# A change to a kernel

A Trainium2 kernel in raw Bass. Each change is traced through the code before it is run; then its result is given, and at the end why.

## The inputs

From the reference program:

~~~python
D_MODEL = 1024
BATCH = 1
SEQ = 512
DEPTH = 1
N_MIXERS = 2
POOL_EXPAND = 2
D_POOL = POOL_EXPAND * D_MODEL
POOL_WINDOWS = (2, 4, 8, 16)
N_POOL_GROUPS = len(POOL_WINDOWS)
POOL_GROUP = D_POOL // N_POOL_GROUPS
HEAD_DIM = 64
N_HEADS = D_MODEL // HEAD_DIM
N_KV = 4
HPG = N_HEADS // N_KV
D_ATT = N_HEADS * HEAD_DIM
D_KV = N_KV * HEAD_DIM
N_BRANCH = 3
CMP_BLOCK = 32
CMP_STRIDE = 16
CMP_HIDDEN = 4 * HEAD_DIM
SEL_BLOCK = 64
SEL_TOPN = 8
WINDOW = 256
Q_BLOCK = 64
NSA_SPLITS = (D_ATT, D_KV, D_KV, D_KV, D_KV, D_KV, D_KV, D_ATT, N_BRANCH * N_HEADS)
NSA_VALUE_SLOTS = (2, 4, 6)
D_NSA_IN = sum(NSA_SPLITS)
N_POOL_LAYERS = (DEPTH + N_MIXERS - 1) // N_MIXERS
N_NSA_LAYERS = DEPTH // N_MIXERS
DN_ALPHA = (2.0 * DEPTH) ** 0.25
DN_BETA = (8.0 * DEPTH) ** -0.25
LN_EPS = 1e-5
NEG_INF = -1e30
FORCE_SCORE = 1e9
CHUNK = 64
MIX_WIDTH = D_MODEL
CONV_W = MIX_WIDTH // 2
LRU_W = MIX_WIDTH - CONV_W
N_CONV_HEADS = 8
N_LRU_HEADS = 8
CONV_HD = CONV_W // N_CONV_HEADS
def setup_inputs(seed=0):
    out = dict(first_inputs(seed))
    for name, value in second_inputs(seed + 1).items():
        if name != "x":
            out[name + "_2"] = value
    return out
def setup_inputs(seed=0):
    import zlib
    import numpy as np
    out = dict(_drawn_inputs(seed))
    spreads = {}
    factors = {'pool_scale': 8.0,
     'norm1_g_2': 5.534,
     'conv_b_b_2': 3.409,
     'b_r_2': 21.672,
     'b_i_2': 8.0,
     'gn_a_2': 52.439,
     'gn_b_2': 59.463,
     'norm2_g_2': 25.721,
     'final_g_2': 25.55}
    for name, (base, spread) in spreads.items():
        noise = np.random.default_rng([zlib.crc32(name.encode()), seed]).standard_normal(out[name].shape)
        drawn = base * np.exp(spread * noise) if base else spread * noise
        out[name] = __import__('jax').numpy.asarray(drawn.astype(out[name].dtype))
    for name, factor in factors.items():
        out[name] = (out[name] * factor).astype(out[name].dtype)
    return out
~~~

## The kernel

This version passes the check below. Parts that the changes do not touch are left out, as marked.

~~~python
import concourse.bass as bass
from concourse import mybir
from contextlib import ExitStack
P = 128
T = 512
NT = T // P
DM = 1024
KD = DM // P
WINDOWS = (2, 4, 8, 16)
NG = len(WINDOWS)
GC = 4
PAD = 16
NKP = NG * GC
ADA_W = 256
ADA_PER_G = 6
# ... lines 16 to 19 left out
NWO = 16
# ... lines 21 to 24 left out
HEADS = 8
TOPK = 16
NKEYS = 128
DKH = 64
RING = 8
EARLY = 3
STEPS = NT * HEADS
BATCH = 2
# ... lines 33 to 39 left out
def mixers_and_peer(nc, x, xT, par, ln_g, ln_b, w_in, w_grp, w_out, w_ada, b_ada, norm1, w_in2,
# ... lines 41 to 43 left out
    with ExitStack() as ctx:
        def sb(name, shape, dt=f32):
            return ctx.enter_context(nc.sbuf_tensor(name, shape, dt))
        def sem(name):
            return ctx.enter_context(nc.semaphore(name))
        XRES = (nc.sbuf_base + 31) // 32 * 32
        xres = sb("xres", [P, NT, DM])
        ada = sb("ada", [P, 6, DM])
        lnw = sb("lnw", [P, 2, DM])
        ident = sb("ident", [P, P])
# ... lines 54 to 58 left out
        stats = sb("stats", [P, 17])
# ... lines 60 to 64 left out
        def view(kb, n):
            at = int(kb * KB)
            return arena[:, at:at + n]
# ... lines 68 to 72 left out
        w_hl = parts("w_hl", 44, 2, DM)
        adaring = view(60, ADA_RING * KD * ADA_W).rearrange("p (r k f) -> p r k f", r=ADA_RING, k=KD)
        upad = view(76, GC * (PAD + T)).rearrange("p (c t) -> p c t", c=GC)
        wa = view(84.25, PAD + T)
        wb = view(86.3125, PAD + T)
        pooled = view(88.375, GC * T).rearrange("p (c t) -> p c t", c=GC)
        zs = view(96.375, GC * T).rearrange("p (c t) -> p c t", c=GC)
        wgrp = view(104.375, GC * T).rearrange("p (c d) -> p c d", c=GC)
# ... lines 81 to 84 left out
        adaacc = view(112.375, ADA_PER_G * ADA_W).rearrange("p (a f) -> p a f", a=ADA_PER_G)
        ntmp = view(118.375, DM)
        xT_s = view(124, KD * T).rearrange("p (k t) -> p k t", k=KD)
        yin = view(124, NKP * T).rearrange("p (c t) -> p c t", c=NKP)
        yin_hi = nc.alloc_sbuf_tensor_at("yin_hi", [P, NKP, T], f32r, offset=ARENA)
        yin_lo = nc.alloc_sbuf_tensor_at("yin_lo", [P, NKP, T], f32r, offset=ARENA + 124 * 1024)
        wres_hl = parts("wres_hl", 60, 4, DM)
        wres2_hl = parts("wres2_hl", 104.375, NRES - 4, DM)
        junk1 = view(92.25, DM)
        h1tmp = view(96.375, 2 * DM).rearrange("p (a f) -> p a f", a=2)
        h1T_hl = parts("h1T_hl", 0, KD, T)
        h1T = view(124, KD * T).rearrange("p (k t) -> p k t", k=KD)
        wout2 = view(60, KD * DM).rearrange("p (k f) -> p k f", k=KD)
        yT = view(92, 2 * NJ * T).rearrange("p (k t) -> p k t", k=2 * NJ)
        tmp = [view(108 + 2.015625 * i, T + 4) for i in range(15)]
        xrp, cx, rt, iu, den, aa, om, hh, gg, gcs, vp, ya, sqa, sqb, rn = tmp
        bdr = view(140, NJ * P).rearrange("p (j f) -> p j f", j=NJ)
        bdi = view(142, NJ * P).rearrange("p (j f) -> p j f", j=NJ)
        xtmp = view(128, DM)
        junk2 = view(151, DM)
        wq = view(0, KD * DM).rearrange("p (k f) -> p k f", k=KD)
# ... lines 106 to 112 stand in the diff
        rest = view(136, 2 * NKEYS)
        gate, dots, acts = (view(137 + 0.125 * i, 2 * TOPK).rearrange("p (e n) -> p e n", e=2) for i in range(3))
        idxf = view(137.5, TOPK)
# ... lines 116 to 123 stand in the diff
                i = n - (NIN + NWO - NRES)
                return wres_hl[:, i, :, :] if i < 4 else wres2_hl[:, i - 4, :, :]
            return w_hl[:, n % 2, :, :]
        def ada_sum(i):
            return ps[GC + i % GC][:, i // GC * ADA_W:(i // GC + 1) * ADA_W]
        topv = sb("topv", [P, 2, TOPK])
        topi = sb("topi", [P, 2, TOPK], u32)
        topf = sb("topf", [P, 2, TOPK])
        best = sb("best", [P, TOPK])
        bpos = sb("bpos", [P, TOPK], u32)
        ab = sb("ab", [P, TOPK, 2], u32)
        abf = sb("abf", [P, TOPK, 2])
        iota16 = sb("iota16", [P, TOPK])
        top1 = sb("top1", [P, 1])
        esum = sb("esum", [P, 1])
        idx = sb("idx", [P, 2, TOPK], u32)
        ps = [ctx.enter_context(nc.psum_tensor(f"ps{i}", [P, T], f32)) for i in range(8)]
# ... lines 141 to 150 left out
        bd_in, keys_in, wout2_in, wq_in, fing_in = map(sem, ("bd_in", "keys_in", "wout2_in", "wq_in", "fing_in"))
        consts = sem("consts")
        vconsts = sem("vconsts")
# ... lines 154 to 168 left out
        pads2 = sem("pads2")
        gates_mm = sem("gates_mm")
        norm_mm = sem("norm_mm")
        xr_copied, gg_ready, gc_copied, sig_ready, sq_ready = map(
            sem, ("xr_copied", "gg_ready", "gc_copied", "sig_ready", "sq_ready"))
        cx_ready, yb_ready, ya_ready, yT_ready = map(sem, ("cx_ready", "yb_ready", "ya_ready", "yT_ready"))
        v_ready = sem("v_ready")
        tanh_ready = sem("tanh_ready")
# ... lines 177 to 194 stand in the diff
        @block.sync
        def _(sp):
            def load_chunk(n):
                if n >= RAW:
                    sp.wait_ge(lo_ready, n - RAW + 1)
                if n < NIN:
                    src = w_in[n // 8, n % 8, :, :]
                elif n < NIN + NWO:
# ... lines 203 to 205 left out
                sp.dma_start(raw[:, n % RAW, :], src).then_inc(raw_arr[n % RAW], 16)
            def load_ada(b):
                if b >= ADA_RING:
                    sp.wait_ge(ada_used[b % ADA_RING], b // ADA_RING)
                sp.dma_start(adaring[:, b % ADA_RING, :, :].rearrange("p k f -> p (k f)"),
                             w_ada[b, :, :]).then_inc(ada_arr[b % ADA_RING], 16)
            def load_grp(g):
                if g:
                    sp.wait_ge(grp_mm, GC * g)
                sp.dma_start(wgrp.rearrange("p c d -> p (c d)"), w_grp[g, :, :]).then_inc(grp_arr, 16)
            for k in range(0, KD, 2):
                sp.dma_start(xT_s[:, k:k + 2, :], xT[k * P:(k + 2) * P, :].rearrange("(k p) t -> p k t", p=P)).then_inc(xT_in[k // 2], 16)
                if k == 0:
                    load_chunk(0)
                    sp.dma_start(pars[:, :], par).then_inc(par_in, 16)
# ... lines 221 to 224 left out
            for g in range(NG):
# ... lines 226 to 232 left out
                if g == 1:
                    sp.dma_start(lnw[:, 0, :], row_on_all(ln_g)).then_inc(ln_in, 16)
                    sp.dma_start(lnw[:, 1, :], row_on_all(ln_b)).then_inc(ln_in, 16)
                if g == 2:
                    sp.wait_ge(ada_added, 2 * ADA_PER_G + ADA_PER_G)
                    sp.dma_start(ntmp, row_on_all(norm2)).then_inc(ntmp_in, 16)
            for n in range(NIN, NIN + NWO + 2):
                load_chunk(n)
                if NIN + 4 <= n < NIN + 4 + NT:
                    t = n - NIN - 4
                    sp.wait_ge(grp_mm, NKP)
                    sp.dma_start(xres[:, t, :], x[t * P:(t + 1) * P, :]).then_inc(x_in, 16)
            sp.wait_ge(yout_mm, 2 * NT)
            sp.wait_ge(bd_zero, 2)
            for e in range(2):
                r = slice(64 * e, 64 * e + 64)
                sp.dma_start(bdr[r, :, r], w_r[e, :, :, :]).then_inc(bd_in, 16)
                sp.dma_start(bdi[r, :, r], w_i[e, :, :, :]).then_inc(bd_in, 16)
            sp.dma_start(keys.rearrange("p h n -> p (h n)"), keysT).then_inc(keys_in, 16)
            for n in range(NIN + NWO + 2, NIN + NWO + 5 * NJ):
                load_chunk(n)
                if n == NIN + NWO + 6:
                    sp.wait_ge(h1_tr, NT)
                    sp.dma_start(wout2.rearrange("p k f -> p (k f)"), w_out2).then_inc(wout2_in, 16)
            sp.wait_ge(w_mm, MM2 + 5 * NJ)
# ... lines 258 to 270 stand in the diff
            nc.gpsimd.memset(ones[:, :], 1.0).then_inc(consts, 1)
            nc.gpsimd.iota(iota16[:, :], pattern=[[1, TOPK]], base=0, channel_multiplier=0,
                           allow_small_or_imprecise_dtypes=True).then_inc(consts, 1)
            nc.gpsimd.iota(invcnt[:, :], pattern=[[1, PAD]], base=1, channel_multiplier=0,
                           allow_small_or_imprecise_dtypes=True).then_inc(consts, 1)
            pool.wait_ge(consts, 4)
            nc.gpsimd.affine_select(out=ident[:, :], in_=ident[:, :], compare_op=ALU.not_equal, fill=1.0,
                                    base=0, pattern=[[-1, P]], channel_multiplier=1).then_inc(consts, 1)
# ... lines 279 to 282 left out
            def ada_quarter(b, part):
                w = adaring[:, 1, :, :]
                if part == 0:
                    pool.wait_ge(ada_arr[1], 16 * (b // ADA_RING + 1))
                if part < 2:
                    k = slice(4 * part, 4 * part + 4)
                    nc.gpsimd.tensor_tensor(w[:, k, :], w[:, k, :],
                                            cact[:, k].unsqueeze(2).to_broadcast([P, 4, ADA_W]), ALU.mult)
                if part == 2:
                    pool.drain()
                    nc.gpsimd.tensor_tensor(w[:, 0:4, :], w[:, 0:4, :], w[:, 4:8, :], ALU.add)
                if part == 3:
                    pool.drain()
                    nc.gpsimd.tensor_tensor(w[:, 0:2, :], w[:, 0:2, :], w[:, 2:4, :], ALU.add)
# ... lines 297 to 299 left out
                    nc.gpsimd.tensor_tensor(adaacc[:, b % ADA_PER_G, :], w[:, 0, :], w[:, 1, :],
                                            ALU.add).then_inc(acc_ready[1], 1)
                    pool.wait_ge(acc_ready[1], 2 * (b // ADA_PER_G) + (b % ADA_PER_G) // 2 + 1)
                    pool.sem_inc(ada_used[1], 1)
            for n in range(NIN + NWO + 2):
# ... lines 305 to 307 left out
                if n < NIN:
                    b = ADA_PER_G * (n // 8)
                    for part in {0: (), 1: (0, 1)}.get(n, (n % 4,)):
                        ada_quarter(b + (1 if n % 8 < 4 else 3), part)
            for t in range(NT):
                for b in range(2):
                    pool.wait_ge(h1_hi, 4 * t + 2 * b + 2)
                    k, tok = slice(4 * b, 4 * b + 4), slice(t * P, (t + 1) * P)
                    nc.gpsimd.tensor_tensor(h1T_hl[:, k, 1, tok], h1T[:, k, tok],
                                            h1T_hl[:, k, 0, tok].bitcast(f32), ALU.subtract).then_inc(h1_lo, 1)
            pool.wait_ge(yout_mm, 2 * NT)
            nc.gpsimd.memset(bdr, 0.0).then_inc(bd_zero, 1)
            nc.gpsimd.memset(bdi, 0.0).then_inc(bd_zero, 1)
# ... lines 321 to 336 stand in the diff
            def split_mm(dst, lhs, rhs, first, final):
                mm(dst, lhsT=lhs[0], rhs=rhs[0], start=first, stop=False)
                mm(dst, lhsT=lhs[0], rhs=rhs[1], start=False, stop=False)
                return mm(dst, lhsT=lhs[1], rhs=rhs[0], start=False, stop=final)
            def chunk_mm(dst, w, x_hl, tok=slice(0, T), x_ready=None):
                for k in range(KD):
                    if x_ready is not None:
                        pe.wait_ge(x_ready, k + 1)
                    c = slice(k * P, (k + 1) * P)
                    last = split_mm(dst[:, tok], (w[:, 0, c], w[:, 1, c]), (x_hl[:, k, 0, tok], x_hl[:, k, 1, tok]),
                                    k == 0, k == KD - 1)
                if tok.stop == T:
                    last.then_inc(w_mm, 1)
            pe.sem_inc(yin_ready, GC)
            pe.sem_inc(z_ready, GC)
            pe.wait_ge(consts, 5)
            pe.wait_ge(vconsts, 1)
            pe.sem_inc(ada_added, ADA_PER_G)
            with pe.Fori(0, NG, 1) as g:
                for s in range(2 * GC):
# ... lines 357 to 362 left out
                    chunk_mm(ps[s], w_hl[:, s % 2, :, :], xT_hl, x_ready=x_lo if s == 0 else None)
                for d in range(GC):
                    for c in range(GC):
                        if d == 0:
                            pe.wait_ge(grp_lo, GC * g + c + 1)
                        f = slice(d * P, (d + 1) * P)
                        last = split_mm(ps[d][:, :], (wgrp_hi[:, c, f], wgrp_lo[:, c, f]),
                                        (pooled_hi[:, c, :], pooled_lo[:, c, :]), c == 0, c == GC - 1)
                    last.then_inc(grp_mm, 1)
                pe.wait_ge(acc_ready[0], 4 * g + 4)
                pe.wait_ge(acc_ready[1], 2 * g + 2)
                for i in range(ADA_PER_G):
                    pe.wait_ge(z_ready, GC * (g + 1) + i % GC + 1)
                    mm(ada_sum(i), lhsT=ones[:, :], rhs=adaacc[:, i, :], start=True, stop=True).then_inc(acc_mm, 1)
            def wout_mm(c, t, first, final):
                bank = ps[4 * (c // 8) + t]
                w = hl_of(NIN + c)
                for i in range(2):
                    k, f = 2 * (c % 8) + i, slice(i * T, (i + 1) * T)
                    tok = slice(t * P, (t + 1) * P)
                    last = split_mm(bank[:, :], (yin_hi[:, k, tok], yin_lo[:, k, tok]), (w[:, 0, f], w[:, 1, f]),
                                    first and i == 0, final and i == 1)
                return last
            for c in range(NWO - NRES):
# ... lines 387 to 390 left out
                for t in range(NT):
                    if c == 0:
                        pe.wait_ge(yin_ready, GC + NKP - NT + t + 1)
                    last = wout_mm(c, t, c % 8 == 0, c == 7)
                last.then_inc(w_mm, 1)
            for t in range(NT):
                for c in range(NWO - NRES, NWO):
                    if t == 0:
                        pe.wait_ge(lo_ready, NIN + c + 1)
                    last = wout_mm(c, t, False, c == NWO - 1)
                last.then_inc(yout_mm, 2)
            def transpose_h1(t):
                pe.wait_ge(h1_ready, t + 1)
                for k in range(KD):
                    bank = ps[t] if k < 4 else ps[4 + t]
                    last = nc.tensor.transpose(bank[:, (k % 4) * P:(k % 4 + 1) * P],
                                               h1tmp[:, t % 2, k * P:(k + 1) * P], ident[:, :])
                last.then_inc(h1_tr, 1)
# ... lines 409 to 422 left out
            pe.wait_ge(h1_lo, 2 * NT)
            read_by = {XR: xr_copied, GR: gg_ready, GCT: gc_copied, XA: v_ready, GB: ya_ready}
            for j in range(NJ):
                for s in range(5):
# ... lines 427 to 435 left out
                    if s == GR:
# ... lines 437 to 440 left out
                        mm(ps[5][:, :], lhsT=bdr[:, j, :], rhs=cx[:, 0:T], start=True, stop=True).then_inc(gates_mm, 1)
                        mm(ps[6][:, :], lhsT=bdi[:, j, :], rhs=cx[:, 0:T], start=True, stop=True).then_inc(gates_mm, 1)
            def wout2_mm(t, half, early):
                for n, k in enumerate(k for k in range(KD) if (k % NJ < NJ - 1) == early):
                    last = mm(ps[2 * t + half][:, :], lhsT=yT[:, k, t * P:(t + 1) * P],
                              rhs=wout2[:, k, half * T:(half + 1) * T], start=early and n == 0,
                              stop=not early and n == 1)
                if not early:
                    last.then_inc(y2_mm, 1)
# ... lines 450 to 464 left out
            def transpose_h2(src, bank):
                for k in range(KD):
                    last = nc.tensor.transpose(ps[bank + k // 4][:, (k % 4) * P:(k % 4 + 1) * P],
                                               src[:, k * P:(k + 1) * P], ident[:, :])
                last.then_inc(h2_tr, 1)
            def query(h, bank):
                for k in range(KD):
                    last = mm(ps[bank][:, 0:P], lhsT=wq[:, k, (h % HEADS) * P:(h % HEADS + 1) * P],
                              rhs=h2T[:, k, :], start=(k == 0), stop=(k == KD - 1))
                last.then_inc(q_mm, 1)
            def score(h, bank):
                for c in range(2):
                    r = slice(DKH * c, DKH * c + DKH)
                    last = mm(ps[bank + c][:, 0:NKEYS], lhsT=qT[r, h % 2, :], rhs=keys[r, h % HEADS, :],
                              start=True, stop=True)
                last.then_inc(score_mm, 1)
            pe.wait_ge(h2_ready, 1)
            transpose_h2(h2[:, 0, :], 0)
            pe.wait_ge(wq_in, 16)
            pe.wait_ge(keys_in, 16)
            pe.wait_ge(h2T_ready, 2)
            query(0, 0)
            query(1, 1)
            pe.wait_ge(q_copied, 1)
            score(0, 6)
            pe.sem_inc(slot_free, EARLY)
            wout2_mm(2, 0, True)
            pe.wait_ge(q_copied, 2)
            pe.wait_ge(y2_read, 2)
            score(1, 2)
            wout2_mm(2, 0, False)
            wout2_mm(2, 1, True)
            wout2_mm(2, 1, False)
            pe.wait_ge(score_ready, 2)
            for half in range(2):
                for early in (True, False):
                    wout2_mm(3, half, early)
# ... lines 502 to 533 stand in the diff
                act.wait_ge(raw_arr[n % RAW], 16 * (n // RAW + 1))
                if NIN + NWO - NRES <= n < NIN + NWO:
                    act.wait_ge(ada_added, ADA_PER_G + NADA)
                elif n >= 2:
                    act.wait_ge(w_mm, n - 1 - (NRES if n >= NIN + NWO else 0))
                nc.scalar.copy(hl_of(n)[:, 0, :], raw[:, n % RAW, :]).then_inc(hi_ready, 1)
            hi_part(0)
            for k in range(KD):
                act.wait_ge(xT_in[k // 2], 16)
                nc.scalar.copy(xT_hl[:, k, 0, :], xT_s[:, k, :]).then_inc(x_hi, 1)
# ... lines 544 to 547 left out
            nc.scalar.activation(lscr[:, 0, :], lscr[:, 0, :], ACT.Exp, scale=-1.0).then_inc(lam_exp, 1)
            act.wait_ge(lam_one, 2)
            nc.scalar.activation(lscr[:, 0, :], lscr[:, 0, :], ACT.Ln).then_inc(lam_ln, 1)
            act.wait_ge(vconsts, 1)
            for g in range(NG):
                for s in range(GC):
# ... lines 554 to 556 left out
                    nc.scalar.copy(upad[:, s, PAD:], ps[s][:, :]).then_inc(u_ready, 1)
                    hi_part(8 * g + s + 2)
                    if g == 0 and s == GC - 1:
                        for n in range(6):
                            act.dma_start(ada[:, n, :], row_on_all(b_ada[n * DM:(n + 1) * DM])).then_inc(bada_in, 16)
                        act.dma_start(ntmp, row_on_all(norm1)).then_inc(ntmp_in, 16)
                for s in range(GC):
# ... lines 564 to 566 left out
                    nc.scalar.activation(zs[:, s, :], ps[GC + s][:, :], ACT.Silu).then_inc(z_ready, 1)
                    def grp_hi_parts(*chunks):
                        for c in chunks:
                            act.wait_ge(grp_arr, 16 * g + 16)
                            nc.scalar.copy(wgrp_hi[:, c, :], wgrp[:, c, :]).then_inc(grp_hi, 1)
                            act.wait_ge(m_ready, GC * g + c + 1)
                            nc.scalar.copy(pooled_hi[:, c, :], pooled[:, c, :]).then_inc(grp_hi, 1)
# ... lines 574 to 578 left out
            for c in range(NKP):
                act.wait_ge(yin_ready, GC + c + 1)
                nc.scalar.copy(yin_hi[:, c, :], yin[:, c, :]).then_inc(yin_hi_ready, 1)
            for n in range(NIN + 2, NIN + NWO + 2):
                hi_part(n)
            def root_of_squares(row, junk, nth):
                act.wait_ge(row_ready, nth)
                nc.scalar.activation(junk, row, ACT.Square, accum_out=stats[:, 14:15])
                act.drain()
                nc.scalar.activation(stats[:, 14:15], stats[:, 14:15], ACT.Sqrt, scale=1.0 / DM,
                                     bias=stats[:, 15:16]).then_inc(root_ready, 1)
            for t in range(NT + 1):
                if t < NT:
                    act.wait_ge(var_ready, t + 1)
                    nc.scalar.activation(stats[:, 13:14], stats[:, 13:14], ACT.Sqrt,
                                         bias=stats[:, 16:17]).then_inc(root_ready, 1)
                    root_of_squares(xres[:, t, :], junk1, t + 1)
                if t:
                    act.wait_ge(h1_tr, t)
                    for b in range(2):
                        k, tok = slice(4 * b, 4 * b + 4), slice((t - 1) * P, t * P)
                        for dst in (h1T_hl[:, k, 0, tok], h1T[:, k, tok]):
                            nc.scalar.copy(dst, ps[4 * b + t - 1][:, :].rearrange("p (k f) -> p k f", k=4)).then_inc(h1_hi, 1)
            act.wait_ge(lrate_ready, 1)
            act.wait_ge(pads2, 1)
            def head_root(n):
# ... lines 605 to 607 left out
                nc.scalar.activation(rn[:, 0:T], ps[7][:, :], ACT.Sqrt, bias=stats[:, 15:16]).then_inc(rn_ready, 1)
# ... lines 609 to 611 left out
            for j in range(NJ):
                act.wait_ge(w_mm, MM2 + 5 * j + XR + 1)
                nc.scalar.copy(xrp[:, 3:3 + T], ps[XR][:, :]).then_inc(xr_copied, 1)
# ... lines 615 to 621 left out
                nc.scalar.activation(gg[:, 0:T], ps[GR][:, :], ACT.Gelu).then_inc(gg_ready, 1)
# ... lines 623 to 629 left out
                nc.scalar.activation(rt[:, 0:T], rt[:, 0:T], ACT.Tanh,
                                     scale=lrate[:, j:j + 1]).then_inc(tanh_ready, 1)
                act.wait_ge(w_mm, MM2 + 5 * j + GCT + 1)
                nc.scalar.copy(gcs[:, 0:T], ps[GCT][:, :]).then_inc(gc_copied, 1)
# ... lines 634 to 648 left out
            def copy_h2T(nth, bank):
                act.wait_ge(h2_tr, nth)
                for b in range(2):
                    nc.scalar.copy(h2T[:, 4 * b:4 * b + 4, :],
                                   ps[bank + b][:, :].rearrange("p (k f) -> p k f", k=4)).then_inc(h2T_ready, 1)
            def copy_q(h, bank, nth):
                act.wait_ge(q_mm, nth)
                nc.scalar.copy(qT[:, h % 2, :], ps[bank][:, 0:P]).then_inc(q_copied, 1)
            def copy_score(bank, nth):
                act.wait_ge(score_mm, nth)
                for c in range(2):
                    nc.scalar.copy(cur[:, c, :], ps[bank + c][:, 0:NKEYS]).then_inc(score_ready, 1)
            root_of_squares(xres[:, 0, :], junk2, NT + 1)
            copy_h2T(1, 0)
            root_of_squares(xres[:, 1, :], junk2, NT + 2)
            copy_q(0, 0, 1)
            copy_score(6, 1)
            copy_q(1, 1, 2)
            act.wait_ge(best_ready, 1)
            nc.scalar.activation(best[:, :], best[:, :], ACT.Exp, accum_out=esum[:, :]).then_inc(exp_ready, 1)
            act.wait_ge(idx_ready, 1)
# ... lines 670 to 697 stand in the diff
            for b in (upad[:, :, 0:PAD], wa[:, 0:PAD], wb[:, 0:PAD]):
                nc.vector.memset(b, 0.0)
            nc.vector.memset(stats[:, 15:16], EPS)
            nc.vector.memset(stats[:, 16:17], LN_EPS)
            nc.vector.memset(headmean[:, :], 0.0)
            dve.drain()
            for e in range(2):
                r = slice(64 * e, 64 * e + 64)
                nc.vector.memset(headmean[r, r], 1.0 / 64)
            dve.drain()
            dve.sem_inc(vconsts, 1)
            for k in range(KD):
                dve.wait_ge(x_hi, k + 1)
                tt(xT_hl[:, k, 1, :], xT_s[:, k, :], xT_hl[:, k, 0, :].bitcast(f32), ALU.subtract).then_inc(x_lo, 1)
# ... lines 712 to 716 left out
            ts(lscr[:, 1, :], lam, -1.0, None, ALU.mult)
            dve.drain()
            tt(lscr[:, 0, :], lam, lscr[:, 1, :], ALU.max).then_inc(lam_one, 1)
            dve.drain()
            ts(lscr[:, 1, :], lscr[:, 1, :], 0.0, None, ALU.max)
            dve.wait_ge(lam_exp, 1)
            ts(lscr[:, 0, :], lscr[:, 0, :], 1.0, None, ALU.add).then_inc(lam_one, 1)
            dve.wait_ge(lam_ln, 1)
            tt(lrate[:, :], lscr[:, 0, :], lscr[:, 1, :], ALU.add)
            dve.drain()
            ts(lrate[:, :], lrate[:, :], -4.0, None, ALU.mult).then_inc(lrate_ready, 1)
            def ada_block(b):
# ... lines 729 to 732 left out
                for k in range(KD):
                    w = adaring[:, b % ADA_RING, k, :]
                    if k == 0:
                        last = ts(dst, w, cact[:, 0:1], None, ALU.mult)
                    else:
                        dve.drain()
                        last = stt(dst, w, cact[:, k:k + 1], dst, ALU.mult, ALU.add)
                last.then_inc(acc_ready[0], 1)
                dve.wait_ge(acc_ready[0], 4 * (b // ADA_PER_G) + (0, 2, 4, 5).index(b % ADA_PER_G) + 1)
                dve.sem_inc(ada_used[b % ADA_RING], 1)
            def ada_add(b):
# ... lines 744 to 747 left out
                last = tt(dst, ada_sum(b % ADA_PER_G), dst, ALU.add)
                if q in (1, 4):
                    dve.wait_ge(ntmp_in, 16 if q == 1 else 32)
                    dve.drain()
                    last = stt(dst, dst, 1.0, ntmp[:, c:c + ADA_W], ALU.add, ALU.mult)
                last.then_inc(ada_added, 1)
# ... lines 754 to 771 left out
            def yin_lo_part(c):
                dve.wait_ge(yin_hi_ready, c + 1)
                tt(yin_lo[:, c, :], yin[:, c, :], yin_hi[:, c, :].bitcast(f32), ALU.subtract).then_inc(yin_lo_ready, 1)
            for g in range(NG):
# ... lines 776 to 780 left out
                for c in range(GC):
                    for n, (dst, src, hi) in enumerate(((wgrp_lo, wgrp, wgrp_hi), (pooled_lo, pooled, pooled_hi))):
                        dve.wait_ge(grp_hi, 2 * GC * g + 2 * c + n + 1)
                        last = tt(dst[:, c, :], src[:, c, :], hi[:, c, :].bitcast(f32), ALU.subtract)
                    last.then_inc(grp_lo, 1)
# ... lines 786 to 789 left out
                for d in range(GC):
# ... lines 791 to 793 left out
                    stt(yin[:, c, :], ps[d][:, :], pars[:, C_SCALE + c:C_SCALE + c + 1], zs[:, d, :],
                        ALU.mult, ALU.mult).then_inc(yin_ready, 1)
# ... lines 796 to 800 left out
            def inverse_root(col, nth):
                dve.wait_ge(root_ready, nth)
                nc.vector.reciprocal(stats[:, col:col + 1], stats[:, col:col + 1])
                dve.drain()
            dve.wait_ge(x_in, 16 * NT)
            dve.wait_ge(ln_in, 32)
            for t in range(NT):
# ... lines 808 to 815 left out
                nc.vector.bn_aggr(stats[:, 12:14],
                                  stats[:, 0:12].rearrange("p (a b) -> p a b", a=2)).then_inc(var_ready, 1)
# ... lines 818 to 820 left out
                stt(row, row, stats[:, 13:14], lnw[:, 1, :], ALU.mult, ALU.add).then_inc(row_ready, 1)
# ... lines 822 to 826 left out
                stt(h1, h1, stats[:, 14:15], ada[:, 0, :], ALU.mult, ALU.add).then_inc(h1_ready, 1)
            dve.wait_ge(h1_lo, 2 * NT)
# ... lines 829 to 831 left out
            dve.sem_inc(pads2, 1)
            def par(col, j):
                return pars[:, col + j:col + j + 1]
            def head_norm(n):
# ... lines 836 to 840 left out
                stt(yT[:, k, :], y[:, 0:T], par(gn, j), rn[:, 0:T], ALU.mult, ALU.mult).then_inc(yT_ready, 1)
            for j in range(NJ):
# ... lines 843 to 846 left out
                for k in range(1, 4):
                    dve.drain()
                    last = stt(c, xrp[:, k:k + T], pars[:, w + k:w + k + 1], c, ALU.mult, ALU.add)
                last.then_inc(cx_ready, 1)
# ... lines 851 to 866 left out
                ts(o, o, 0.0, None, ALU.max).then_inc(om_ready, 1)
                dve.wait_ge(w_mm, MM2 + 5 * j + XA + 1)
                dve.wait_ge(gc_copied, j + 1)
                tt(vp[:, 2:2 + T], gcs[:, 0:T], ps[XA][:, :], ALU.mult).then_inc(v_ready, 1)
# ... lines 871 to 883 left out
                tt(y, y, h, ALU.mult).then_inc(yb_ready, 1)
                dve.wait_ge(w_mm, MM2 + 5 * j + GB + 1)
                tt(ca, ca, ps[GB][:, :], ALU.mult).then_inc(ya_ready, 1)
            head_norm(2 * NJ - 2)
            head_norm(2 * NJ - 1)
            def make_h2(t):
# ... lines 890 to 892 left out
                for half in range(2):
                    c = slice(half * T, (half + 1) * T)
                    last = tt(xtmp[:, c], ps[2 * t + half][:, :], ada[:, 2, c], ALU.mult)
                last.then_inc(y2_read, 1)
                dve.drain()
                tt(row, row, xtmp, ALU.add).then_inc(row_ready, 1)
# ... lines 899 to 901 left out
                stt(hrow, hrow, stats[:, 14:15], ada[:, 3, :], ALU.mult, ALU.add).then_inc(h2_ready, 1)
# ... lines 903 to 905 left out
            def choose(part, to):
# ... lines 907 to 919 left out
                if part == 2:
# ... lines 921 to 926 left out
                    nc.vector.match_replace(rest, best[:, 0:8], cf, LOWEST)
                if part == 3:
                    nc.vector.max(best[:, 8:16], rest)
                    dve.drain()
                    nc.vector.max_index(bpos[:, 8:16], best[:, 8:16], rest)
                    nc.vector.tensor_copy(top1[:, :], best[:, 0:1])
                    dve.drain()
                    ts(ab[:, :, 0], bpos[:, :], 4, None, ALU.logical_shift_right)
                    ts(ab[:, :, 1], bpos[:, :], TOPK - 1, None, ALU.bitwise_and)
                    ts(best[:, :], best[:, :], top1[:, 0:1], None, ALU.subtract).then_inc(best_ready, 1)
                    dve.drain()
                    nc.vector.tensor_copy(abf[:, :, :], ab[:, :, :])
                if part == 4:
                    tt(hot, abf[:, :, :].unsqueeze(3).to_broadcast([P, TOPK, 2, TOPK]),
                       iota16[:, :].unsqueeze(1).unsqueeze(1).to_broadcast([P, TOPK, 2, TOPK]), ALU.is_equal)
                    dve.drain()
                    tt(hot, hot, topf[:, :, :].unsqueeze(1).to_broadcast([P, TOPK, 2, TOPK]), ALU.mult)
                    dve.drain()
                    nc.vector.tensor_reduce(idxf, hot.rearrange("p k c a -> p k (c a)"), AX.X, ALU.add)
                    dve.drain()
                    nc.vector.tensor_copy(idx[:, to, :], idxf).then_inc(idx_ready, 1)
                if part == 5:
                    nc.vector.reciprocal(esum[:, :], esum[:, :])
                    dve.drain()
                    ts(gate[:, to, :], best[:, :], esum[:, 0:1], None, ALU.mult)
                    dve.drain()
            dve.wait_ge(score_ready, 2)
            for part in range(5):
                choose(part, 0)
            dve.wait_ge(exp_ready, 1)
            choose(5, 0)
            make_h2(2)
            dve.wait_ge(score_ready, 4)
# ... lines 960 to 1013 stand in the diff
    import concourse.bacc as bacc
    from concourse.bass_utils import run_bass_kernel_spmd
    a = {k: np.asarray(v) for k, v in inputs.items()}
    def channels(v):
        v = v.reshape(-1, v.shape[-1] // P, P)
        return v.transpose(2, 1, 0).reshape(P, -1)
    def k_major(w):
        return w.reshape(-1, P, w.shape[-1]).transpose(1, 0, 2).reshape(P, -1)
    w_in = a["pool_w_in"][0].reshape(KD, P, 2, NG, GC, P)
    w_in = w_in.transpose(3, 2, 4, 1, 0, 5).reshape(NG, 2 * GC, P, DM)
    w_in2 = a["w_in_2"][0].reshape(KD, P, 5, NJ, P)
    w_in2 = w_in2[:, :, [3, 4, 1, 2, 0]].transpose(3, 2, 1, 0, 4).reshape(NJ, 5, P, DM)
    w_ada = a["w_ada_2"][0].reshape(KD, P, NADA, ADA_W).transpose(2, 1, 0, 3).reshape(NADA, P, KD * ADA_W)
    arrays = {
        "x": a["x"][0],
        "xT": a["x"][0].T,
        "par": np.concatenate([
# ... lines 1031 to 1033 left out
            channels(a["gn_b_2"])], axis=1),
# ... lines 1035 to 1037 left out
        "w_out": a["pool_w_out"][0].reshape(8, 2, P, 2, T).transpose(3, 0, 2, 1, 4).reshape(NWO, P, DM),
# ... lines 1039 to 1045 left out
        "keysT": a["sub_keys_2"][0].transpose(1, 3, 0, 2).reshape(P, HEADS * NKEYS),
# ... lines 1047 to 1059 left out
~~~

## The check

Each version is built for the chip and then run in the instruction-level simulator with its race detector on. The run must end, and the outputs must be finite and agree with the reference within bounds. A version can fail by a data race, a semaphore race, a deadlock, NaN or inf, wrong values, a read of memory that it has not written, or a refusal by the build. The simulator fills memory that was never written with NaN and refuses most reads of bytes that still belong to an earlier tile.

## Change 1, to the kernel above

~~~diff
--- before.py
+++ after.py
@@ -106,7 +106,7 @@
         ring = view(32, RING * 2 * DM).rearrange("p (r f) -> p r f", r=RING)
         outb = view(96, DM)
         diag = view(100, RING * P).rearrange("p (r f) -> p r f", r=RING)
-        h2 = view(108, (NT + 1) * DM).rearrange("p (t f) -> p t f", t=NT + 1)
+        h2 = view(108, NT * DM).rearrange("p (t f) -> p t f", t=NT)
         cur = view(132, 2 * NKEYS).rearrange("p (c n) -> p c n", c=2)
         cand = view(133, TOPK * TOPK).rearrange("p (a b) -> p a b", a=TOPK)
         hot = view(134, TOPK * 2 * TOPK).rearrange("p (k c a) -> p k c a", k=TOPK, c=2)
@@ -116,8 +116,6 @@
         keys = view(144, HEADS * NKEYS).rearrange("p (h n) -> p h n", h=HEADS)
         h2T = lnw[:, 0, :].rearrange("p (k f) -> p k f", k=KD)
         qT = ada[:, 0, 0:2 * P].rearrange("p (a t) -> p a t", a=2)
-        h2next = ada[:, 1, :]
-        h2cur = ada[:, 2, :]
         fing = ada[:, 3, :]
         def hl_of(n):
             if NIN + NWO - NRES <= n < NIN + NWO:
@@ -177,18 +175,19 @@
         om_ready, om_root = sem("om_ready"), sem("om_root")
         var_ready, row_ready, root_ready = sem("var_ready"), sem("row_ready"), sem("root_ready")
         rn_ready = sem("rn_ready")
-        h2n_ready = sem("h2n_ready")
         y2_mm, y2_read, h2_ready, h2_tr, h2T_ready = map(
             sem, ("y2_mm", "y2_read", "h2_ready", "h2_tr", "h2T_ready"))
         q_mm, q_copied, score_mm, score_ready = map(sem, ("q_mm", "q_copied", "score_mm", "score_ready"))
         arr = [sem(f"arr{r}") for r in range(RING)]
         slot_free = sem("slot_free")
-        pool_go = sem("pool_go")
-        vec_go = sem("vec_go")
         best_ready, exp_ready, idx_ready = map(sem, ("best_ready", "exp_ready", "idx_ready"))
         dots_done, gelu_done, diag_ready = map(sem, ("dots_done", "gelu_done", "diag_ready"))
         tile_mm, tile_read = sem("tile_mm"), sem("tile_read")
-        out_ready, out_stored, outb_free = sem("out_ready"), sem("out_stored"), sem("outb_free")
+        out_ready, out_stored = sem("out_ready"), sem("out_stored")
+        def acc_bank(t, half):
+            return ps[4 * (t % 2) + half]
+        def score_out(h, c):
+            return ps[6 + c][:, h % 2 * NKEYS:(h % 2 + 1) * NKEYS]
         block = ctx.enter_context(nc.Block())
         def row_on_all(row):
             return row.rearrange("(a n) -> a n", a=1).to_broadcast([P, DM])
@@ -258,13 +257,12 @@
             sp.dma_start(wq.rearrange("p k f -> p (k f)"), w_q).then_inc(wq_in, 16)
             sp.wait_ge(h2_ready, NT)
             sp.dma_start(fing, row_on_all(final_g)).then_inc(fing_in, 16)
-            with sp.Fori(0, NT, 1) as t:
+            for t in range(NT):
                 for half in range(2):
                     sp.wait_ge(out_ready, 2 * t + half + 1)
                     c = slice(half * T, (half + 1) * T)
-                    sp.dma_start(out[bass.ds(t * P, P), c], outb[:, c]).then_inc(out_stored, 16)
-                sp.wait_ge(out_stored, 32 * t + 32)
-                sp.sem_inc(outb_free, 1)
+                    sp.dma_start(out[t * P:(t + 1) * P, c], outb[:, c]).then_inc(out_stored, 16)
+            sp.wait_ge(out_stored, 32 * NT)
         @block.gpsimd
         def _(pool):
             nc.gpsimd.memset(ident[:, :], 0.0).then_inc(consts, 1)
@@ -321,16 +319,13 @@
             for n in range(NIN + NWO + 2, NIN + NWO + 5 * NJ):
                 lo_part(n)
             pool.wait_ge(w_mm, MM2 + 5 * NJ)
-            with pool.Fori(0, STEPS // 2, 1) as i:
-                for e in range(2):
-                    pool.wait_ge(idx_ready, 2 * i + e + 1)
-                    pool.sem_inc(pool_go, 1)
-                    for n in range(TOPK):
-                        pool.wait_ge(slot_free, 2 * TOPK * i + TOPK * e + n + 1)
-                        pool.sem_inc(pool_go, 1)
-                        nc.gpsimd.indirect_dma_start(
-                            ring[:, n % RING, :], None, experts,
-                            bass.IndirectOffsetOnAxis(ap=idx[:, e, n:n + 1], axis=0)).then_inc(arr[n % RING], 16)
+            for step in range(STEPS):
+                pool.wait_ge(idx_ready, step + 1)
+                for n in range(TOPK):
+                    pool.wait_ge(slot_free, TOPK * step + n + 1)
+                    nc.gpsimd.indirect_dma_start(
+                        ring[:, n % RING, :], None, experts,
+                        bass.IndirectOffsetOnAxis(ap=idx[:, step % 2, n:n + 1], axis=0)).then_inc(arr[n % RING], 16)
         @block.tensor
         def _(pe):
             mm = nc.tensor.matmul
@@ -502,32 +497,33 @@
             pe.wait_ge(y2_mm, 2 * NT)
             pe.sem_inc(slot_free, RING - EARLY)
             pe.wait_ge(y2_read, NT)
-            pe.sem_inc(tile_read, 2)
-            pe.wait_ge(vconsts, 2)
-            with pe.Fori(0, NT, 1) as t:
-                pe.wait_ge(tile_read, 2 * t + 2)
-                for e in range(HEADS):
-                    h = e + 2
-                    for n in range(TOPK):
-                        pe.wait_ge(diag_ready, t * (HEADS * TOPK) + TOPK * e + n + 1)
-                        for half in range(2):
-                            last = mm(ps[half][:, :], lhsT=diag[:, n % RING, :],
-                                      rhs=ring[:, n % RING, DM + half * T:DM + (half + 1) * T],
-                                      start=(e == 0 and n == 0), stop=(e == HEADS - 1 and n == TOPK - 1))
-                            if e == HEADS - 1 and n == TOPK - 1 and half == 0:
-                                last.then_inc(tile_mm, 1)
-                        last.then_inc(slot_free, 1)
-                        if n == 1:
-                            if h == HEADS:
-                                pe.wait_ge(h2T_ready, 2 * t + 4)
-                            query(h, 2 + h % 2)
-                        if n == 5:
-                            pe.wait_ge(q_copied, HEADS * t + h + 1)
-                            pe.wait_ge(score_ready, 2 * HEADS * t + 2 * (h - 1))
-                            score(h, 4 + 2 * (h % 2))
-                        if n == 7 and h == HEADS - 1:
-                            pe.wait_ge(h2n_ready, t + 1)
-                            transpose_h2(h2next, 2)
+            for step in range(STEPS):
+                t, e, h = step // HEADS, step % HEADS, step + 2
+                if e == 0 and t >= 2:
+                    pe.wait_ge(tile_read, 2 * (t - 1))
+                for n in range(TOPK):
+                    pe.wait_ge(diag_ready, TOPK * step + n + 1)
+                    for half in range(2):
+                        last = mm(acc_bank(t, half)[:, :], lhsT=diag[:, n % RING, :],
+                                  rhs=ring[:, n % RING, DM + half * T:DM + (half + 1) * T],
+                                  start=(e == 0 and n == 0), stop=(e == HEADS - 1 and n == TOPK - 1))
+                        if e == HEADS - 1 and n == TOPK - 1 and half == 0:
+                            last.then_inc(tile_mm, 1)
+                    last.then_inc(slot_free, 1)
+                    if n == 1 and h < STEPS:
+                        if h % HEADS == 0:
+                            pe.wait_ge(h2T_ready, 2 * (h // HEADS) + 2)
+                        query(h, 2 + h % 2)
+                    if n == 5 and h < STEPS:
+                        pe.wait_ge(q_copied, h + 1)
+                        pe.wait_ge(score_ready, 2 * (h - 1))
+                        for c in range(2):
+                            r = slice(DKH * c, DKH * c + DKH)
+                            last = mm(score_out(h, c), lhsT=qT[r, h % 2, :],
+                                      rhs=keys[r, h % HEADS, :], start=True, stop=True)
+                        last.then_inc(score_mm, 1)
+                    if n == 7 and e == HEADS - 3 and t + 1 < NT:
+                        transpose_h2(h2[:, t + 1, :], 2)
         @block.scalar
         def _(act):
             def hi_part(n):
@@ -670,28 +666,28 @@
             copy_score(2, 2)
             root_of_squares(xres[:, 2, :], junk2, NT + 3)
             root_of_squares(xres[:, 3, :], junk2, NT + 4)
-            act.wait_ge(vconsts, 2)
-            with act.Fori(0, NT, 1) as t:
-                for e in range(HEADS):
-                    step, h = t * HEADS + e, e + 2
-                    for b in range(TOPK // BATCH):
-                        act.wait_ge(dots_done, step * TOPK + BATCH * (b + 1))
-                        nc.scalar.activation(acts[:, e % 2, BATCH * b:BATCH * (b + 1)],
-                                             dots[:, e % 2, BATCH * b:BATCH * (b + 1)], ACT.Gelu).then_inc(gelu_done, 1)
-                        if b == 1:
-                            copy_q(h, 2 + h % 2, HEADS * t + h + 1)
-                        if b == 2 and h == HEADS - 2:
-                            act.wait_ge(h2_tr, t + 1)
-                            nc.scalar.copy(h2next, h2[:, t + 1, :]).then_inc(h2n_ready, 1)
-                        if b == 3:
-                            act.wait_ge(best_ready, step + 2)
-                            nc.scalar.activation(best[:, :], best[:, :], ACT.Exp,
-                                                 accum_out=esum[:, :]).then_inc(exp_ready, 1)
-                            act.wait_ge(idx_ready, step + 2)
-                            copy_score(4 + 2 * (h % 2), HEADS * t + h + 1)
-                        if b == 5 and h == HEADS - 1:
-                            copy_h2T(t + 2, 2)
-                root_of_squares(outb, junk2, 2 * NT + 1 + t)
+            for step in range(STEPS):
+                t, e, h = step // HEADS, step % HEADS, step + 2
+                for b in range(TOPK // BATCH):
+                    act.wait_ge(dots_done, step * TOPK + BATCH * (b + 1))
+                    nc.scalar.activation(acts[:, e % 2, BATCH * b:BATCH * (b + 1)],
+                                         dots[:, e % 2, BATCH * b:BATCH * (b + 1)], ACT.Gelu).then_inc(gelu_done, 1)
+                    if b == 1 and h < STEPS:
+                        copy_q(h, 2 + h % 2, h + 1)
+                    if b == 3 and step + 1 < STEPS:
+                        act.wait_ge(best_ready, step + 2)
+                        nc.scalar.activation(best[:, :], best[:, :], ACT.Exp,
+                                             accum_out=esum[:, :]).then_inc(exp_ready, 1)
+                    if b == 3 and h < STEPS:
+                        act.wait_ge(idx_ready, step + 2)
+                        act.wait_ge(score_mm, h + 1)
+                        for c in range(2):
+                            nc.scalar.copy(cur[:, c, :], score_out(h, c)).then_inc(score_ready, 1)
+                    if b == 5 and e == HEADS - 3 and t + 1 < NT:
+                        copy_h2T(t + 2, 2)
+                    if b == 5 and e == 1 and t:
+                        root_of_squares(outb, junk2, 2 * NT + t)
+            root_of_squares(outb, junk2, 3 * NT)
         @block.vector
         def _(dve):
             tt, ts, stt = nc.vector.tensor_tensor, nc.vector.tensor_scalar, nc.vector.scalar_tensor_tensor
@@ -960,54 +956,55 @@
             choose(0, 1)
             choose(1, 1)
             make_h2(3)
-            nc.vector.memset(h2[:, NT, :], 0.0)
-            dve.drain()
-            dve.sem_inc(vconsts, 1)
-            dve.sem_inc(outb_free, 1)
-            nc.vector.tensor_copy(h2cur, h2[:, 0, :])
-            dve.drain()
-            beside = {0: 2, 1: 3, 2: 4, 4: 5, 5: 0, 6: 1}
-            with dve.Fori(0, NT, 1) as t:
-                with dve.Fori(0, HEADS // 2, 1) as i:
-                    for e in range(2):
-                        step = t * HEADS + i * 2 + e
-                        for b in range(TOPK // BATCH):
-                            for n in range(BATCH * b, BATCH * (b + 1)):
-                                dve.wait_ge(arr[n % RING], step * (16 * TOPK // RING) + 16 * (n // RING + 1))
-                                urow = ring[:, n % RING, 0:DM]
-                                nc.vector.tensor_tensor_reduce(
-                                    out=urow, in0=urow, in1=h2cur, scale=1.0, scalar=0.0, op0=ALU.mult,
-                                    op1=ALU.add, accum_out=dots[:, e, n:n + 1]).then_inc(dots_done, 1)
-                            if b in beside:
-                                part = beside[b]
-                                if part == 0:
-                                    dve.wait_ge(score_ready, 2 * step + 6)
-                                    dve.sem_inc(vec_go, 1)
-                                if part == 5:
-                                    dve.wait_ge(exp_ready, step + 2)
-                                    dve.sem_inc(vec_go, 1)
-                                choose(part, 1 - e)
-                            dve.wait_ge(gelu_done, step * (TOPK // BATCH) + b + 1)
-                            for n in range(BATCH * b, BATCH * (b + 1)):
-                                ts(diag[:, n % RING, :], ident[:, :], acts[:, e, n:n + 1], gate[:, e, n:n + 1],
-                                   ALU.mult, ALU.mult).then_inc(diag_ready, 1)
-                dve.wait_ge(fing_in, 16)
-                dve.wait_ge(outb_free, t + 1)
-                for half in range(2):
-                    if half == 0:
+            def output(t, piece):
+                if piece < 2:
+                    if piece == 0:
                         dve.wait_ge(tile_mm, t + 1)
+                        if t:
+                            dve.wait_ge(out_stored, 32 * t)
                     else:
                         dve.wait_ge(slot_free, (t + 1) * (HEADS * TOPK) + RING)
-                    c = slice(half * T, (half + 1) * T)
-                    tt(outb[:, c], ps[half][:, :], ada[:, 5, c], ALU.mult).then_inc(tile_read, 1)
-                    dve.drain()
-                    last = tt(outb[:, c], outb[:, c], xres[:, t, c], ALU.add)
-                last.then_inc(row_ready, 1)
-                nc.vector.tensor_copy(h2cur, h2[:, t + 1, :])
-                inverse_root(14, 3 * NT + 1 + t)
-                for half in range(2):
-                    c = slice(half * T, (half + 1) * T)
-                    stt(outb[:, c], outb[:, c], stats[:, 14:15], fing[:, c], ALU.mult, ALU.mult).then_inc(out_ready, 1)
+                    c = slice(piece * T, (piece + 1) * T)
+                    tt(outb[:, c], acc_bank(t, piece)[:, :], ada[:, 5, c], ALU.mult).then_inc(tile_read, 1)
+                if piece == 2:
+                    dve.drain()
+                    for half in range(2):
+                        c = slice(half * T, (half + 1) * T)
+                        last = tt(outb[:, c], outb[:, c], xres[:, t, c], ALU.add)
+                    last.then_inc(row_ready, 1)
+                if piece == 3:
+                    dve.wait_ge(fing_in, 16)
+                    inverse_root(14, 3 * NT + 1 + t)
+                    for half in range(2):
+                        c = slice(half * T, (half + 1) * T)
+                        stt(outb[:, c], outb[:, c], stats[:, 14:15], fing[:, c],
+                            ALU.mult, ALU.mult).then_inc(out_ready, 1)
+            beside = {0: 2, 1: 3, 2: 4, 4: 5, 5: 0, 6: 1}
+            for step in range(STEPS):
+                t, e = step // HEADS, step % HEADS
+                for b in range(TOPK // BATCH):
+                    for n in range(BATCH * b, BATCH * (b + 1)):
+                        dve.wait_ge(arr[n % RING], 16 * (step * TOPK // RING + n // RING + 1))
+                        urow = ring[:, n % RING, 0:DM]
+                        nc.vector.tensor_tensor_reduce(
+                            out=urow, in0=urow, in1=h2[:, t, :], scale=1.0, scalar=0.0, op0=ALU.mult,
+                            op1=ALU.add, accum_out=dots[:, e % 2, n:n + 1]).then_inc(dots_done, 1)
+                    if b in beside:
+                        part = beside[b]
+                        if step + (2 if part < 2 else 1) < STEPS:
+                            if part == 0:
+                                dve.wait_ge(score_ready, 2 * step + 6)
+                            if part == 5:
+                                dve.wait_ge(exp_ready, step + 2)
+                            choose(part, (step + 1) % 2)
+                    elif t and e < 2:
+                        output(t - 1, 2 * e + b // 4)
+                    dve.wait_ge(gelu_done, step * (TOPK // BATCH) + b + 1)
+                    for n in range(BATCH * b, BATCH * (b + 1)):
+                        ts(diag[:, n % RING, :], ident[:, :], acts[:, e % 2, n:n + 1], gate[:, e % 2, n:n + 1],
+                           ALU.mult, ALU.mult).then_inc(diag_ready, 1)
+            for piece in range(4):
+                output(NT - 1, piece)
 _OUT = (1, T, DM)
 def kernel(**inputs):
     import numpy as np
~~~

### Trace

1. Hunks in order.
 - `h2` loses its fifth row (108-124 KB instead of 108-128).
 - `h2next` and `h2cur` go.
 - Semaphores `h2n_ready`, `pool_go`, `vec_go`, `outb_free` go. `acc_bank(t, half)` and `score_out(h, c)` arrive.
 - SP: a Python loop over `out`, with one final `out_stored` wait.
 - Pool: unrolled gathers, `idx[:, step % 2, ...]`.
 - PE: unrolled; accumulators in ps0/1 or ps4/5, queries in ps2/3, scores in ps6/7; transposes move to e = 5.
 - ACT: unrolled with guards; `root_of_squares(outb, ...)` moves to e = 1, b = 5 of the next tile.
 - DVE: `output(t, piece)` is spread over the next tile; dots read `h2[:, t, :]`; memset, drains and the `vconsts` increment go.

2. Does a score collide in a bank? Score h at step h-2, n=5 writes ps6/ps7 and waits `q_copied >= h + 1` and `score_ready >= 2*(h-1)`; the second covers copies of heads 0..h-2. The copy of head h-1 reads the same banks at other columns, and disjoint columns still collide. For h=3, score(3) is at PE step 1. Head 2 is copied by ACT at step 0, b=3. DVE at step 0, b=5 waits `score_ready >= 6`, meaning heads 0..2 are copied, and only later increments `diag_ready` for step 1. PE waits `diag_ready >= 16+6` first. At h=31 (step 29), DVE step 28 waits 62, which is heads 0..30, and its guard 28+2<32 keeps that wait. The `score_ready` wait in part 0 carries the order.

3. Score at step 0 (h=2): ps6/7 last held score(0), then `wout2_mm(3, ...)`. PE has passed `y2_read >= NT`, incremented by make_h2(3)'s reads. Query(2) writes ps2, which held score(1). DVE waited `score_ready >= 4` before make_h2(3), so the same wait covers it. The two score matmuls use different row halves but go to ps6 and ps7, so no two row tiles share a bank.

4. Query banks: h in ps[2+h%2]. Query(h) follows the previous step's `q_copied >= h`, so head h-2 is out. qT slot h%2: copy_q(h) waits q_mm h+1, and PE issued score(h-2) earlier, its matmuls completing in order. Query 31 is at step 29; steps 30 and 31 skip on both PE and ACT (`h < STEPS`).

5. Transposes: step 5, n=7 writes ps2/ps3. Query 7 (ps3) was copied by the `q_copied >= 8` wait at n=5, and query 6 before it. ACT at b=5 waits h2_tr 2, with one from the prologue. Query 8 at step 6 waits h2T_ready 4 (2 + 2). At step 13: h2_tr 3, and query 16 waits 6. At step 21: h2_tr 4, query 24 waits 8. Tile 3 has none. h2T is overwritten after all queries of the tile, since transposes follow query 8t+7 on PE.

6. Is h2[:, 1..3] complete for PE without the removed `vconsts` drain? Make_h2(3) writes row 3 before the loop. DVE then runs parts 3 and 4 with `dve.drain()` in step 0, and later increments `diag_ready`, which PE waits on long before step 21. DVE's own dots of tile 0 read row 0, written far earlier. ACT's lost `vconsts` wait protected the extra h2 row and h2next; neither is now touched. ACT's first loop access, acts, stands behind `dots_done >= 2`.

7. Accumulators: tile 0 ps0/1, tile 1 ps4/5, tile 2 ps0/1, tile 3 ps4/5. PE at t=2 waits tile_read 2, at t=3 waits 4. The prologue's `pe.sem_inc(tile_read, 2)` is gone, so counts are DVE's alone: two per tile. Output(0) reads at step 8, b=3 and b=7. The first use of ps0/1 follows q_copied 2 and y2_read 4, and ps4/5 follows y2_read 4. `start=True` in scores and queries clears bits only in banks 6/7 and 2/3, never an open accumulator's bank.

8. Output pieces: only b=3 and b=7 are outside `beside`, so `2*e + b//4` gives 0,1 at e=0 and 2,3 at e=1. Piece 0 waits tile_mm t+1, the half-0 matmul. Piece 1 waits slot_free (t+1)*128+8. The seed is 3+5=8 and each n adds one, so that value means PE's last half-1 matmul of the tile is done. DVE has issued every diag for that tile, so PE can reach it.

9. row_ready: 4 from the first norm, 4 from make_h2, then one per output. ACT waits 8+t at tile t for output(t-1), and 12 last: right. root_ready: 8+4=12, then inverse_root waits 13+t. DVE piece 2 (b=3) precedes ACT b=5, and piece 3 (b=7) follows it. Up to there ACT waits on nothing as late as piece 3, so there is no cycle.

10. Piece 2 issues two adds, and only the second increments row_ready while ACT reads both halves. Are both finished? The Trainium skill's VectorE page describes a per-op drain before the next op, and says only that same-engine read-after-write is unsafe. The checked prologue hands two tensors to PE through one `last.then_inc(grp_lo, 1)`, which shows how the detector treats such a pair. Within piece 2 the drain separates it from piece 1's product. Piece 3's multiplies follow the drain in inverse_root and ACT's root_ready.

11. outb reuse: piece 0 of output t waits out_stored 32*t. Only tiles 0..t-1 have issued DMAs then, because the next ones need out_ready, so the total equals the wait and no partial count fills it. Each half's DMA waits its own `out_ready` 2t+half+1. fing is awaited in piece 3; its load follows h2_ready 4, after the last read of ada[:, 3].

12. ACT versus DVE guards: exp runs for step<31, parts 2-5 run for step<31; score copies for step<30, parts 0,1 for step<30. Step 0, b=3: best_ready 2 (part 3 at b=1), idx_ready 2 (part 4 at b=2), both earlier on DVE. Score_mm 3 needs PE n=5, which needs diag b=2. DVE b=4 waits exp_ready 2, b=5 waits score_ready 6; both are reachable. At step 30, parts 2..5 prepare head 31 and need exp_ready 32: ACT gives it (31<32).

13. Gathers: arr wait is 16*(2*step + n//8 + 1); last is 16*64, and each slot gets 64 gathers. idx[:, to] is rewritten at step s, b=2 for step s+1. Its previous readers, step s-1's gathers, were all awaited on arr by DVE. Ring slots refill on slot_free, after the matmul that followed the dots. `pool_go` and `vec_go` have no printed waiter.

14. Operand checks: `step*TOPK//RING` is 2*step, e%2 equals step%2, `h % 2 * NKEYS` gives columns 0 or 128. h2[:, t, :] is [P, 1024] in SBUF, as urow is. Junk2 at 151-155 KB overlaps nothing live. Choose's hidden lines cannot be checked here, but they are called with the same parts and the same alternation.

15. The riskiest new access is score h in ps6/ps7 beside the copy of head h-1; `dve.wait_ge(score_ready, 2 * step + 6)` before the next diags closes it. Second is the pair of adds under one row_ready. Counts, guards and bank lifetimes all agree, so a pass is expected.

Verdict before the run: it passes the check (chance of passing: 88 in 100).

### Result

The version passed the check. It also gave the right result on a Trainium2 chip.

## Why change 1 passed

A near version failed with a data race:

~~~text
PsumBankConflict: PSUM bank conflict (core 0): PE WRITE(ps6) and the earlier PE WRITE(ps6) both use PSUM bank 6, partitions 0-31, and nothing orders them: the earlier instruction is PE instruction #2057 and engine PE is only synchronized with PE instructions through #2048. PSUM collision: two Tensor Engine matmuls from different row tiles (stationary operands at SBUF partitions 0 and 64, tiling mode 64x128) write the same PSUM bank quadrant (partitions 0-127 and 0-127) without ordering. The PE array runs different row tiles of one tiling mode concurrently; on trn2 this is NRT error 1004 (PSUM_COLLISION) at 4 or more fp32 columns per matmul and silently wrong sums at 1-2 columns.
[cut]
~~~

From that version to this one:

~~~diff
--- before.py
+++ after.py
@@ -187,4 +187,6 @@
         def acc_bank(t, half):
             return ps[4 * (t % 2) + half]
+        def score_out(h, c):
+            return ps[6 + c][:, h % 2 * NKEYS:(h % 2 + 1) * NKEYS]
         block = ctx.enter_context(nc.Block())
         def row_on_all(row):
@@ -518,5 +520,5 @@
                         for c in range(2):
                             r = slice(DKH * c, DKH * c + DKH)
-                            last = mm(ps[6 + h % 2][:, c * NKEYS:(c + 1) * NKEYS], lhsT=qT[r, h % 2, :],
+                            last = mm(score_out(h, c), lhsT=qT[r, h % 2, :],
                                       rhs=keys[r, h % HEADS, :], start=True, stop=True)
                         last.then_inc(score_mm, 1)
@@ -681,6 +683,5 @@
                         act.wait_ge(score_mm, h + 1)
                         for c in range(2):
-                            nc.scalar.copy(cur[:, c, :],
-                                           ps[6 + h % 2][:, c * NKEYS:(c + 1) * NKEYS]).then_inc(score_ready, 1)
+                            nc.scalar.copy(cur[:, c, :], score_out(h, c)).then_inc(score_ready, 1)
                     if b == 5 and e == HEADS - 3 and t + 1 < NT:
                         copy_h2T(t + 2, 2)
~~~

The easiest place to break is the pair of score matmuls in each head. They take `lhsT=qT[r, h % 2, :]` with `r = slice(DKH * c, DKH * c + DKH)`, so c=0 starts at SBUF partition 0 and c=1 at partition 64: two row tiles. Nothing stands between them. The PSUM page and the message give the rule: different row tiles of one tiling mode must not write one bank quadrant without ordering, and disjoint columns do not help.

`return ps[6 + c][:, h % 2 * NKEYS:(h % 2 + 1) * NKEYS]` picks the bank by c, so row tile 0 always writes ps6 and row tile 64 always ps7. The head's parity picks only the columns. The earlier kernel was safe likewise, through `ps[bank + c]`.

The near version wrote `ps[6 + h % 2][:, c * NKEYS:(c + 1) * NKEYS]`, both row tiles into one bank. Its message reports exactly this on ps6, stationary partitions 0 and 64. The pair is likely c=0 and c=1 of one even head, since the message names no head.

The chosen layout makes neighbouring heads share banks, so PE writing head h could meet ACT reading head h-1. DVE's `dve.wait_ge(score_ready, 2 * step + 6)`, met before the next step's `diag_ready` increments, orders them: 6 covers heads 0 to 2 before score 3, and 62 covers heads 0 to 30 before score 31.

The trace in hindsight. Step 3 decided it: "go to ps6 and ps7, so no two row tiles share a bank". That is the hazard the near version hit. Step 2 closed the other side, the shared banks between neighbouring heads, and its values 6 and 62 recount correctly. One remark in step 1 is false: the transposes do not move to e = 5, since the old condition `h == HEADS - 1` with `h = e + 2` already put them there; what changed is their source, from `h2next` to `h2[:, t + 1, :]`, the `h2n_ready` wait before them, which went, and the new guard. Nothing later rests on that remark. The final ranking put the PE-to-ACT order first and did not list the row tiles among the riskiest accesses, though step 3 had closed them.

Step 10 leaned partly on another pair of instructions in the checked kernel; the pass settles that the checker accepts two adds under one `row_ready` increment. The correct chip run agrees without proving every timing. Step 14 rested on left-out lines of `choose`; the pass shows no fault there.

To carry over. When matmul outputs are repacked into fewer or different PSUM banks, list each matmul's stationary start partition beside its bank: row tiles 0 and 64 of one tiling mode need separate banks, separate quadrants or an ordering between them. Then check which wait orders the reader of a shared bank against the next write.
